# A change to a kernel

A Trainium2 kernel in raw Bass. Each change is traced through the code before it is run; then its result is given, and at the end why.

## The inputs

From the reference program:

~~~python
D_MODEL = 2048
BATCH = 1
SEQ = 256
DEPTH = 1
DEC_BATCH = 8
DEC_SEQ = 1
PAST_LEN = 2048
PAGE_SIZE = 128
N_META = 16
S5_WIDTH = D_MODEL // 2
S5_GROUP_CH = 16
S5_GROUPS = S5_WIDTH // S5_GROUP_CH
S5_STATE = 64
HG_WIDTH = D_MODEL - S5_WIDTH
HG_HEAD_DIM = 128
HG_HEADS = HG_WIDTH // HG_HEAD_DIM
HG_CHUNK = 64
IN_WIDTH = S5_WIDTH + 4 * HG_WIDTH
N_EXPERT_GROUPS = 4
EXPERTS_PER_GROUP = 8
N_EXPERTS = N_EXPERT_GROUPS * EXPERTS_PER_GROUP
EXPERT_TOP_K = 2
EXPERT_HIDDEN = D_MODEL // 4
EPS = 1e-6
kernel_name = "hymba_s5_hgrn2_hmoe_step"
~~~

The reference program's inputs, by name, type and shape:

~~~text
x_prompt: float32 [1, 256, 2048]
x_sample: float32 [8, 1, 2048]
state_s5_re: float32 [1, 8, 64, 64]
state_s5_im: float32 [1, 8, 64, 64]
state_hgrn: float32 [1, 8, 8, 128, 128]
meta_tokens: float32 [16, 2048]
norm_mix: float32 [1, 2048]
w_in: float32 [1, 2048, 5120]
s5_A_re: float32 [1, 64, 64]
s5_A_im: float32 [1, 64, 64]
s5_log_step: float32 [1, 64]
s5_B_re: float32 [1, 64, 64, 16]
s5_B_im: float32 [1, 64, 64, 16]
s5_C_re: float32 [1, 64, 16, 64]
s5_C_im: float32 [1, 64, 16, 64]
s5_D: float32 [1, 1024]
s5_w_glu: float32 [1, 1024, 1024]
s5_b_glu: float32 [1, 1024]
s5_out_gain: float32 [1, 1024]
hg_lb_logits: float32 [2, 1024]
hg_out_gain: float32 [1, 1024]
w_out: float32 [1, 2048, 2048]
norm_ffn: float32 [1, 2048]
w_coarse: float32 [1, 2048, 4]
b_coarse: float32 [1, 4]
w_fine: float32 [1, 2048, 32]
b_fine: float32 [1, 32]
w_gate: float32 [1, 32, 2048, 512]
w_up: float32 [1, 32, 2048, 512]
w_down: float32 [1, 32, 512, 2048]
norm_final: float32 [2048]
~~~

## The kernel

This version passes the check below. Parts that the changes do not touch are left out, as marked.

~~~python
import math
from contextlib import ExitStack
import concourse.bass as bass
from concourse import mybir
F32 = mybir.dt.float32
I32 = mybir.dt.int32
U32 = mybir.dt.uint32
U8 = mybir.dt.uint8
ALU = mybir.AluOpType
ACT = mybir.ActivationFunctionType
AX = mybir.AxisListType
P = 128
# ... lines 13 to 22 left out
    def add(self, ins):
        ins.then_inc(self.sem, 1)
        self.n += 1
    def settle(self):
        self.eng.wait_ge(self.sem, self.n)
    def link(self, ins):
        self.add(ins)
        self.settle()
def hymba_step(nc, t):
    SEQ, D = t["x_prompt"].shape[1:]
    NS = t["x_sample"].shape[0]
    NM = t["meta_tokens"].shape[0]
    TP = NM + SEQ
    T = TP + NS
    TT = [P, P, T - 2 * P]
    KD = D // P
    G5, P5, C5 = t["s5_B_re"].shape[1:]
    W5 = G5 * C5
    N5 = W5 // P
    NJ = G5 * P5 // P
    HG = t["hg_out_gain"].shape[1]
    NH = HG // P
    NE, _, FH = t["w_gate"].shape[1:]
# ... lines 46 to 48 left out
    CB = 256
    CAP = 64
    ROUNDS = -(-T // CAP)
    LAST = TP - 2 * P
    assert D == 2 * W5 == 2 * HG and NE % 2 == 0 and T <= 3 * P and NS == NH and TT[2] == LAST + NS
    ctx = ExitStack()
    with ctx:
        def sb(name, shape, dt=F32):
            return ctx.enter_context(nc.sbuf_tensor(name, shape, dt))
# ... lines 58 to 61 left out
        AR_N = 5 * N5 * T + KD * T + 2 * 33 * NJ + 8536
        arena = sb("arena", [P, AR_N])
        ident = sb("ident", [P, P])
        ones = sb("ones", [P, P])
        upper = sb("upper", [P, P])
        vecs = sb("vecs", [P, 80])
        sc5 = sb("sc5", [P, 6, NJ])
        masks = sb("masks", [P, 8, P], U8)
        eps_col = sb("eps_col", [P, 1])
# ... lines 71 to 77 stand in the diff
                self.base, self.at = base, at
            def __call__(self, *shape):
                n = math.prod(shape)
                v = self.base[:, self.at:self.at + n]
                self.at += n
                if len(shape) > 1:
                    names = "abcd"[:len(shape)]
                    v = v.rearrange(f"p ({' '.join(names)}) -> p {' '.join(names)}",
                                    **{n_: s for n_, s in zip(names, shape)})
                return v
        upair = ring[:, 4:6, :].rearrange("p a n -> p (a n)")
        c = Carver(arena, 0)
        uT, gT = c(N5, T), c(NH, T)
        gT_at, x1_at = N5 * T, c.at
        qT, GT, kT = c(NH, T), c(NH, T), c(NH, T)
        xnT_at = c.at
        xnT = c(KD, T)
        tab_at = c.at
        turn_table = c(2, NJ, 33)
        rest_at = c.at
        c = Carver(arena, rest_at)
# ... lines 99 to 105 stand in the diff
        Craw, CP = [c(N5, P5), c(N5, P5)], [c(N5, 2, P5), c(N5, 2, P5)]
        Btmp = [c(NJ, C5), c(NJ, C5)]
        assert c.at == rest_at + 7168
        Zs, fin = c(2, NS, NJ), c(2, 1 + NS, NJ)
# ... lines 110 to 112 left out
        LW = [TP if b <= 8 else 2 * P for b in LV]
        LO = [sum(LW[:i]) for i in range(len(LV))]
        c = Carver(arena, rest_at)
        QK = [c(sum(LW)), c(sum(LW))]
        att, qG, kG = ([c(TP), c(TP)] for _ in range(3))
        kGt, Sst = ([c(3, P), c(3, P)] for _ in range(2))
        assert c.at <= rest_at + 7168
# ... lines 120 to 126 stand in the diff
        xraw = Carver(arena, x1_at)(3, D)
        c = Carver(upair, 0)
        v_tok = c(3, HG)
        mat_at = c.at
        BT, CT = [c(N5, P), c(N5, P)], [c(N5, P), c(N5, P)]
        v_part = c(4, CB)
        assert c.at <= 2 * SLOT
# ... lines 134 to 139 stand in the diff
        ang_r, ang_n, ang_cos, ang_sin = (c(NJ, 33) for _ in range(4))
        z_tmp = [c(NS, NJ), c(NS, NJ)]
        assert c.at <= 2 * SLOT
        c = Carver(arena, tab_at)
        iI, iJ, iX, iota_i = (c(P).bitcast(I32) for _ in range(4))
        mX, mG, mL = c(P), c(P), c(P)
        c = Carver(arena, x1_at)
        x1, wr = c(3, D), c(KD, NG + NE)
        assert c.at <= xnT_at
# ... lines 149 to 153 left out
        _, xg0, xg1 = c(D), c(D), c(D)
# ... lines 155 to 177 left out
        gmax, fmax = sb("gmax", [P, 3, 8]), sb("fmax", [P, 3, 8])
        gidx, fidx = sb("gidx", [P, 3, 8], U32), sb("fidx", [P, 3, 8], U32)
        extra_i = sb("extra_i", [P, 1], I32)
        idx_tok = [sb(f"idx_tok{i}", [CAP, 1], U32) for i in range(2)]
        idx_dst = [sb(f"idx_dst{i}", [CAP, 1], U32) for i in range(2)]
# ... lines 183 to 188 stand in the diff
            return [sem(n) for n in names.split()]
        x_loaded, vec_loaded, s5_loaded, wr_loaded = sems("x_loaded vec_loaded s5_loaded wr_loaded")
        slot_loaded = [sem(f"slot_loaded{i}") for i in range(6)]
        pool_consts, dve_consts, act_step, dve_step, pool_step = sems("pool_consts dve_consts act_step dve_step pool_step")
        x_rms, xn_made, xt_done, xt_copied, vec_t, vec_copied = sems("x_rms xn_made xt_done xt_copied vec_t vec_copied")
        lb_in, lb_exp = sems("lb_in lb_exp")
        s5_exp_in, s5_exp, s5_sin_in, s5_sin, s5r_ready = sems("s5_exp_in s5_exp s5_sin_in s5_sin s5r_ready")
        par_t, par_copied, ang_ready, table_ready = sems("par_t par_copied ang_ready table_ready")
        mat_ready, mat_t, mat_copied = sems("mat_ready mat_t mat_copied")
        proj_done, proj_read, v_summed, g_done, g_read, silu_done = sems(
            "proj_done proj_read v_summed g_done g_read silu_done")
        bu_done, bu_read, turn_ready, turn_used = sems("bu_done bu_read turn_ready turn_used")
        h_ready, h_used, y_done, y5_ready, fin_copied = sems("h_ready h_used y_done y5_ready fin_copied")
        gelu_done, k_ready, lnf_done, G_ready = sems("gelu_done k_ready lnf_done G_ready")
        diff_ready, exp_ready, qk_ready, att_done, att_read = sems("diff_ready exp_ready qk_ready att_done att_read")
        kgt_done, kgt_copied, st_done, st_ready, o_done, o_copied = sems("kgt_done kgt_copied st_done st_ready o_done o_copied")
# ... lines 205 to 211 stand in the diff
        x_again, out_done, x1_ready = sems("x_again out_done x1_ready")
        r_rms, r_rstd, xn2_ready, xn2_stored, xt2_done, xt2_copied = sems(
            "r_rms r_rstd xn2_ready xn2_stored xt2_done xt2_copied")
        logit_done, sm_in, sm_exp, route_ready, rank_done, lists_ready = sems(
            "logit_done sm_in sm_exp route_ready rank_done lists_ready")
        oh_ready, list_done, idx_ready, tr_done, xgT_ready, wait_carried = sems(
            "oh_ready list_done idx_ready tr_done xgT_ready wait_carried")
        gathered, scattered = ([sem(f"{n}{i}") for i in range(2)] for n in ("gathered", "scattered"))
        gate_up_done, act_ready, h_made, hT_done, hT_ready, down_done, rows_ready, rows_free = sems(
            "gate_up_done act_ready h_made hT_done hT_ready down_done rows_ready rows_free")
        moe_done, gfin_loaded, ysum_done, f_rms, out_ready, out_stored = sems(
            "moe_done gfin_loaded ysum_done f_rms out_ready out_stored")
        yrow_loaded = [sem(f"yrow_loaded{i}") for i in range(2)]
        PART_AT = {"u": 0, "q": W5, "f": W5 + HG, "v": W5 + 2 * HG, "g": W5 + 3 * HG}
        NB = W5 // CB
        STEPS = [(part, m) for part in "ufqv" for m in range(NB)]
        NW, NO = len(STEPS), D // CB
        PRE_SLOTS = 4
        HEAD_BLOCKS = [("g", 0, 2), ("glu", 0, 4), ("g", 1, 4), ("g", 2, 6), ("glu", 1, 8), ("g", 3, 8)]
        G_BLOCK = [NW + i for i, blk in enumerate(HEAD_BLOCKS) if blk[0] == "g"]
        GLU_BLOCK = [NW + i for i, blk in enumerate(HEAD_BLOCKS) if blk[0] == "glu"]
        OUT_AT = NW + len(HEAD_BLOCKS)
# ... lines 234 to 246 stand in the diff
        G_TILE = NJ - NH
        assert STEP_OF[G_TILE] > LN_STEP
        def token_rows(tile):
# ... lines 250 to 254 left out
            return [(0, prompt[2 * P - NM:SEQ]), (LAST, sample)]
# ... lines 256 to 268 left out
        def _(sp):
            def load_gate_up(e, q):
                w = t["w_gate"] if q % 2 == 0 else t["w_up"]
                half = D // 2
# ... lines 273 to 275 left out
            def load_down(e, s):
                half = FH // 2
# ... lines 278 to 280 left out
            def pre_load(n):
                last = n - PRE_SLOTS
                if last >= OUT_AT:
                    sp.wait_ge(out_done, 2 * (last - OUT_AT + 1))
                elif last >= NW:
                    kind, _, used = HEAD_BLOCKS[last - NW]
                    sp.wait_ge(g_done if kind == "g" else glu_done, used)
                elif last >= 0:
                    sp.wait_ge(proj_done, 2 * (last + 1))
# ... lines 290 to 301 left out
            for tile in range(3):
                for at, rows in token_rows(tile):
                    sp.dma_start(xraw[at:at + rows.shape[0], tile, :], rows).then_inc(x_loaded, 16)
            for n in range(NW + PRE_SLOTS):
                pre_load(n)
            def load_S0(b):
                if b >= 3:
                    sp.wait_ge(os_done, b - 2)
                    sp.wait_ge(S0_stored[b % 3], 16 * (b // 3))
                else:
# ... lines 312 to 321 stand in the diff
                if b + 3 < NS:
                    load_S0(b + 3)
                for n in {0: (20,), 2: (22,), 3: (21,), 4: (23,)}.get(b, ()):
                    pre_load(n)
            sp.wait_ge(yT_ready, 2)
            for tile in range(3):
                for at, rows in token_rows(tile):
                    sp.dma_start(x1[at:at + rows.shape[0], tile, :], rows).then_inc(x_again, 16)
            sp.dma_start(wr[:, :, 0:NG], t["w_coarse"][0].rearrange("(k p) n -> p k n", p=P)).then_inc(wr_loaded, 16)
            sp.dma_start(wr[:, :, NG:NG + NE], t["w_fine"][0].rearrange("(k p) n -> p k n", p=P)).then_inc(wr_loaded, 16)
            for n in range(OUT_AT + 2, NPRE):
                pre_load(n)
            for b in range(2):
                sp.wait_ge(S0_stored[b], 16 * len(range(b, NS, 3)))
            for s in (4, 5):
                load_down(0, s)
            for q in range(4):
                sp.wait_ge(out_done, 2 * (NO - 3 + q))
                load_gate_up(0, q)
            def round_loads(R):
                with sp.Fori(1 if is_first(R) else 0, NE) as e:
                    x = e + R * NE
                    for q in range(4):
                        sp.wait_ge(gate_up_done, x * 2 + (q // 2 - 1))
                        load_gate_up(e, q)
                    for s in (4, 5):
                        sp.wait_ge(down_done, x * 2 + (s - 5))
                        load_down(e, s)
            run_rounds(sp, round_loads)
            sp.wait_ge(moe_done, 1)
            sp.dma_start(gfin, t["norm_final"].rearrange("(a n) -> a n", a=1).broadcast_to([P, D])).then_inc(gfin_loaded, 16)
            for tile in range(3):
                if tile == 2:
                    sp.wait_ge(ysum_done, 1)
# ... lines 356 to 360 left out
            for tile in range(3):
                sp.wait_ge(out_ready, tile + 1)
                if tile == 0:
                    sp.dma_start(y[0:P - NM, :], x1[NM:P, 0, :]).then_inc(out_stored, 16)
                elif tile == 1:
                    sp.dma_start(y[P - NM:2 * P - NM, :], x1[:, 1, :]).then_inc(out_stored, 16)
                else:
                    sp.dma_start(y[2 * P - NM:SEQ, :], x1[0:LAST, 2, :]).then_inc(out_stored, 16)
                    sp.dma_start(t["y_sample"][:, 0, :], x1[LAST:LAST + NS, 2, :]).then_inc(out_stored, 16)
            sp.wait_ge(out_stored, 64)
            for b in range(3):
                sp.wait_ge(S0_stored[b], 16 * len(range(b, NS, 3)))
            for b in range(2):
                sp.wait_ge(st_stored[b], 16 * NH // 2)
        @block.scalar
        def _(act):
            for name, at in (("norm_mix", V_MIX), ("norm_ffn", V_FFN), ("s5_D", V_D), ("s5_b_glu", V_BGLU),
                             ("s5_out_gain", V_G5), ("hg_lb_logits", V_LB0), ("hg_out_gain", V_GH)):
                rows = t[name].rearrange("a (k p) -> (a k) p", p=P)
                act.dma_start(vrow[at:at + rows.shape[0], :], rows).then_inc(vec_loaded, 16)
# ... lines 381 to 383 left out
            for z, name in enumerate(("state_s5_re", "state_s5_im")):
                src = t[name][0].rearrange("(h b) (j g) p -> h b j (g p)", g=2, h=2)
                for half in range(2):
                    act.dma_start(h0row[:, z, half, :], src[half].rearrange("b j n -> (b j) n")).then_inc(s5_loaded, 16)
# ... lines 388 to 390 left out
            act.dma_start(bias36[:, 0:NG], t["b_coarse"].broadcast_to([P, NG])).then_inc(wr_loaded, 16)
            act.dma_start(bias36[:, NG:NG + NE], t["b_fine"].broadcast_to([P, NE])).then_inc(wr_loaded, 16)
            step = Chain(act, act_step)
            def token_rms(src, scratch, signal):
# ... lines 395 to 398 left out
                for tile in range(3):
                    n = TT[tile]
                    s = token_stats[0:n, tile:tile + 1]
                    nc.scalar.activation(s, s, ACT.Sqrt, bias=eps_col[0:n, :], scale=1.0 / D).then_inc(signal, 1)
# ... lines 403 to 409 left out
            act.wait_ge(lb_in, 1)
            nc.scalar.activation(lb_tmp[:, 0:2, :], lb_tmp[:, 0:2, :], ACT.Exp).then_inc(lb_exp, 1)
            act.wait_ge(s5_sin_in, 1)
            nc.scalar.activation(r5[0:NJ, 6, :], r5[0:NJ, 4, :], ACT.Sin).then_inc(s5_sin, 1)
            nc.scalar.activation(r5[0:NJ, 7, :], r5[0:NJ, 5, :], ACT.Sin).then_inc(s5_sin, 1)
            for z, ang in ((1, ang_sin), (0, ang_cos)):
                act.wait_ge(ang_ready, 2 - z)
                nc.scalar.activation(turn_table[:, z], ang, ACT.Sin, scale=6.283185).then_inc(table_ready, 1)
            def evac(n, b):
                part, m = STEPS[n]
                unit = 2 * n + b
                act.wait_ge(proj_done, unit + 1)
                bank, i = PB[unit % 4], 2 * m + b
                if part == "u":
                    ins = nc.scalar.activation(uT[:, i, :], bank[:, 0:T], ACT.Copy)
                elif part == "f":
                    ins = nc.scalar.activation(GT[:, i, :], bank[:, 0:T], ACT.Sigmoid)
                elif part == "q":
                    ins = nc.scalar.activation(qT[:, i, :], bank[:, 0:T], ACT.Copy, scale=float(P) ** -0.5)
                elif b == 0:
                    ins = nc.scalar.activation(v_tok[:, 0:2, m * CB:(m + 1) * CB],
                                               bank[:, 0:2 * CB].rearrange("p (a n) -> p a n", a=2), ACT.Copy)
                else:
                    if m:
                        act.wait_ge(v_summed, m)
                    for a in range(4):
                        ins = nc.scalar.activation(v_part[0:TT[2], a, :], bank[32 * a:32 * a + TT[2], 0:CB], ACT.Copy)
# ... lines 437 to 443 stand in the diff
                if STEPS[n] == ("v", 0):
# ... lines 445 to 453 stand in the diff
            keep_last(NJ - 1)
            act.wait_ge(y5_ready, N5)
            nc.scalar.activation(uT, uT, ACT.Gelu_apprx_tanh).then_inc(gelu_done, 1)
            def keep_g(i):
                act.wait_ge(g_done, i + 1)
                nc.scalar.activation(gT[:, i, :], PB[2][:, 0:T], ACT.Copy).then_inc(g_read, 1)
            def exponents(h):
# ... lines 461 to 467 left out
                nc.scalar.activation(qG[b], GT[:, h, 0:TP], ACT.Exp)
                nc.scalar.activation(chunk_decay[b][:, :], GT[:, h, 2 * P - 1:TP:LAST], ACT.Exp)
                for c0, n in CHUNKS:
                    ins = nc.scalar.activation(kG[b][:, c0:c0 + n], GT[:, h, c0:c0 + n], ACT.Exp,
                                               bias=GT[:, h, c0 + n - 1:c0 + n], scale=-1.0)
                ins.then_inc(exp_ready, 1)
            keep_g(0)
            act.wait_ge(fin_copied, NJ)
# ... lines 476 to 487 stand in the diff
                act.wait_ge(o_done, h + 1)
                nc.scalar.activation(kT[:, h, 0:TP], PB[6][:, 0:TP], ACT.Copy).then_inc(o_copied, 1)
            act.wait_ge(g_read, NH)
            nc.scalar.activation(gT, gT, ACT.Silu).then_inc(silu_done, 1)
            act.wait_ge(y5g_ready, 1)
            nc.scalar.activation(sgT, uT, ACT.Square).then_inc(sq_ready, 1)
            act.wait_ge(samp_copied, 1)
            act.wait_ge(o_copied, NH)
            nc.scalar.activation(qT, kT, ACT.Square).then_inc(sq_ready, 1)
            act.wait_ge(ss_done, 1)
            nc.scalar.activation(rms5, PB[3][:, 0:T], ACT.Sqrt, bias=eps_col[:, :], scale=1.0 / W5).then_inc(rt_ready, 1)
            for h in range(NH):
                act.wait_ge(ss_done, h + 2)
                nc.scalar.activation(GT[:, h, :], PB[4 + h % 2][:, 0:T], ACT.Sqrt, bias=eps_col[:, :],
                                     scale=1.0 / P).then_inc(rt_ready, 1)
            for z in range(2):
                act.wait_ge(fin_t, z + 1)
                nc.scalar.activation(fin_rows[0:3 * NJ, z, :, :], PB[z][0:3 * NJ, 0:3 * P].rearrange("p (a n) -> p a n", a=3),
                                     ACT.Copy).then_inc(fin_read, 1)
            act.wait_ge(fin_read, 2)
            for z, (pn, sn) in enumerate((("s5_re_prompt", "s5_re_sample"), ("s5_im_prompt", "s5_im_sample"))):
                act.dma_start(t[pn][0, 0].rearrange("(j g) p -> j (g p)", g=2), fin_rows[0:NJ, z, 0, :]).then_inc(fin_stored, 16)
                rows = t[sn][0].rearrange("b (j g) p -> (b j) (g p)", g=2)
                act.dma_start(rows[0:2 * NJ], fin_rows[NJ:3 * NJ, z, 0, :]).then_inc(fin_stored, 16)
                act.dma_start(rows[2 * NJ:5 * NJ], fin_rows[0:3 * NJ, z, 1, :]).then_inc(fin_stored, 16)
                act.dma_start(rows[5 * NJ:8 * NJ], fin_rows[0:3 * NJ, z, 2, :]).then_inc(fin_stored, 16)
            act.wait_ge(fin_stored, 16 * 8)
            act.wait_ge(x1_ready, 2 * NO)
            act.wait_ge(S0_stored[2], 16 * len(range(2, NS, 3)))
            token_rms(x1, yout[0], r_rms)
            act.wait_ge(r_rstd, 1)
            for tile in range(3):
                n = TT[tile]
                nc.scalar.activation(xn_rows[0:n, tile, :], x1[0:n, tile, :], ACT.Copy,
                                     scale=token_stats[0:n, 3 + tile:4 + tile]).then_inc(xn2_ready, 1)
# ... lines 523 to 528 left out
            nc.scalar.activation(chunk_decay[0][:, :], chunk_decay[0][:, :], ACT.Copy).then_inc(rows_ready, 1)
            def round_act(R):
                with act.Fori(0, NE // 2) as i:
                    for b in range(2):
# ... lines 533 to 536 left out
                        nc.scalar.activation(up[0:CAP, :], PB[b][CAP:P, :], ACT.Copy).then_inc(act_ready, 1)
# ... lines 538 to 544 left out
            for tile in range(3):
# ... lines 546 to 549 left out
                nc.scalar.activation(s, s, ACT.Sqrt, bias=eps_col[0:n, :], scale=1.0 / D).then_inc(f_rms, 1)
        @block.gpsimd
        def _(pool):
# ... lines 553 to 567 left out
            pool.wait_ge(table_ready, 2)
            pool.wait_ge(mat_t, 8)
            for j in range(NJ):
                b = j % 2
                if j >= 2:
                    pool.wait_ge(turn_used, j - 1)
# ... lines 574 to 587 left out
            pool.wait_ge(y5_ready, N5)
            for h in range(NH):
# ... lines 590 to 601 left out
                pool.tensor_tensor(S0[h % 3], S0[h % 3], fs[:, :, h:h + 1].broadcast_to([P, NH, P]), ALU.mult) \
                    .then_inc(S0_decayed, 1)
# ... lines 604 to 635 left out
        def _(pe):
            pe.wait_ge(pool_consts, 4)
            pe.wait_ge(vec_loaded, 16 * 7)
            pe.transpose(PB[7][:, 0:80], vrow[0:80, :], ident[0:80, 0:80]).then_inc(vec_t, 1)
            def transpose_tokens(src, ready, done, copied):
                for tile in range(3):
                    n = TT[tile]
                    pe.wait_ge(ready, tile + 1)
                    for q in range(KD // 4):
# ... lines 645 to 647 left out
                        for a in range(4):
                            k = 4 * q + a
                            ins = pe.transpose(PB[unit % 4][:, a * P:a * P + n], src[0:n, tile, k * P:(k + 1) * P],
                                               ident[0:n, 0:n])
                        ins.then_inc(done, 1)
            transpose_tokens(xraw, xn_made, xt_done, xt_copied)
            def last_tile(bank, lhs, w):
                for k in range(KD):
                    at = 32 * (k % 4)
# ... lines 657 to 663 stand in the diff
                pe.wait_ge(slot_loaded[s], 16 * (n // PRE_SLOTS + 1))
                if n == 0:
                    pe.wait_ge(xt_copied, 12)
                for b in range(2):
                    unit = 2 * n + b
                    if unit >= 4:
                        pe.wait_ge(proj_read, unit - 3)
                    bank = PB[unit % 4]
# ... lines 672 to 692 stand in the diff
                if j % 4 == 0:
                    pe.wait_ge(proj_read, i + 1)
                if j >= 1:
                    pe.wait_ge(bu_read, j)
                else:
                    pe.wait_ge(mat_copied, 8)
                for z in range(2):
                    ins = pe.matmul(PB[4 + z][:, 0:T], BT[z][rows, i, :], uT[rows, i, :], start=True, stop=True)
                ins.then_inc(bu_done, 1)
            def y_of(j):
                i, a = j // 4, j % 4
                pe.wait_ge(h_ready, j + 1)
# ... lines 705 to 711 stand in the diff
                if n == 0:
                    pe.wait_ge(s5r_ready, 1)
                    pe.wait_ge(vec_copied, 1)
                    for q, row in enumerate((3, 5, 8, 9, 6, 7)):
                        ins = pe.transpose(PB[7][:, P + q * NJ:P + (q + 1) * NJ], r5[0:NJ, row, :], ident[0:NJ, 0:NJ])
                    ins.then_inc(par_t, 1)
                    for z in range(2):
                        for half in range(2):
                            at = z * 2 * P + half * P
                            ins = pe.transpose(PB[6][:, at:at + P], h0row[:, z, half, :], ident[:, :])
                    ins.then_inc(par_t, 1)
                else:
                    pe.wait_ge(mat_ready, n)
                    pe.wait_ge(par_copied, 2)
                    for z in range(2):
                        for q in range(2):
                            bank = PB[4 + 2 * z + q]
                            if n == 2:
                                pe.wait_ge(mat_copied, 2 * z + q + 1)
                            for a in range(4):
                                i = 4 * q + a
                                src = BP[z][:, i, :] if n == 1 else CP[z][:, i].rearrange("p a b -> p (a b)")
                                ins = pe.transpose(bank[:, a * P:(a + 1) * P], src, ident[:, :])
# ... lines 735 to 749 stand in the diff
                if ks[0] == 0:
                    pe.wait_ge(slot_loaded[s], 16 * (n // PRE_SLOTS + 1))
                    if i >= 1:
                        pe.wait_ge(glu_read, i)
                for k in ks:
                    ins = pe.matmul(PB[2][:, 0:T], slot(s, KD)[:, k, (i % 2) * P:(i % 2 + 1) * P], xnT[:, k, :],
                                    start=(k == 0), stop=(k == KD - 1))
                if ks[-1] == KD - 1:
# ... lines 758 to 774 stand in the diff
                s = n % PRE_SLOTS
                pe.wait_ge(slot_loaded[s], 16 * (n // PRE_SLOTS + 1))
                for k in range(N5):
                    ins = pe.matmul(PB[2][:, 0:T], slot(s, N5)[:, k, (h % 4) * P:(h % 4 + 1) * P], uT[:, k, :],
                                    start=(k == 0), stop=(k == N5 - 1))
                ins.then_inc(glu_done, 1)
# ... lines 781 to 808 left out
                if h >= 1:
                    pe.wait_ge(o_copied, h)
                for q, (c0, n_) in enumerate(CHUNKS):
                    if q:
                        pe.matmul(PB[6][:, c0:c0 + n_], Sst[b][:, q - 1, :], qG[b][:, c0:c0 + n_], start=True, stop=False)
                    ins = pe.matmul(PB[6][:, c0:c0 + n_], v_tok[0:n_, q, cols], att[b][0:n_, c0:c0 + n_],
# ... lines 815 to 824 stand in the diff
                    ins = pe.transpose(PB[z][0:3 * NJ, a * P:(a + 1) * P], flat[:, a * 3 * NJ:(a + 1) * 3 * NJ], ident[:, :])
                ins.then_inc(fin_t, 1)
            pe.wait_ge(sq_ready, 1)
            for i in range(N5):
                ins = pe.matmul(PB[3][:, 0:T], ones[:, :], sgT[:, i, :], start=(i == 0), stop=(i == N5 - 1))
            ins.then_inc(ss_done, 1)
            pe.wait_ge(sq_ready, 2)
            for h in range(NH):
                if h >= 2:
                    pe.wait_ge(rt_ready, h)
                pe.matmul(PB[4 + h % 2][:, 0:T], ones[:, :], qT[:, h, :], start=True, stop=True).then_inc(ss_done, 1)
# ... lines 836 to 880 left out
            def turn_64(out, rows, waits):
                eye = ident[0:CAP, 0:CAP]
                return pe.matmul(out, rows, eye, start=True, stop=True) if waits else pe.transpose(out, rows, eye)
# ... lines 884 to 887 left out
            def round_pe(R):
# ... lines 889 to 896 left out
                with pe.Fori(0, NE // 2) as i:
                    for b in range(2):
# ... lines 899 to 924 left out
                        for half in range(2):
                            pe.wait_ge(slot_loaded[4 + half], x * 16 + 16)
# ... lines 927 to 936 left out
        def _(dve):
# ... lines 938 to 951 left out
            nc.vector.tensor_copy(vecs[:, :], PB[7][:, 0:80]).then_inc(vec_copied, 1)
# ... lines 953 to 966 left out
            TTo(lb_tmp[:, 1, :], vecs[:, V_LB1:V_LB1 + 8], lb_tmp[:, 2, :], ALU.subtract).then_inc(lb_in, 1)
# ... lines 968 to 1046 left out
            TS(ang_sin, ang_sin, 0.5, -0.5, ALU.min, ALU.max).then_inc(ang_ready, 1)
# ... lines 1048 to 1050 left out
            TS(ang_cos, ang_cos, 0.5, -0.5, ALU.min, ALU.max).then_inc(ang_ready, 1)
            fr, fi = (sc5[:, q, :].unsqueeze(2).broadcast_to([P, NJ, C5]) for q in (4, 5))
            for z in range(2):
# ... lines 1054 to 1057 left out
                for g in range(2):
                    rows = slice(64 * g, 64 * g + 64)
# ... lines 1060 to 1066 left out
            dve.wait_ge(table_ready, 2)
# ... lines 1068 to 1073 left out
            def make_k(h):
                dve.wait_ge(proj_read, 4 * NB)
                step.link(TS(GT[:, h, :], GT[:, h, :], one_minus_lb[:, h:h + 1], lb[:, h:h + 1], ALU.mult, ALU.add))
                step.add(nc.vector.tensor_copy(fs[:, h, :], GT[:, h, TP:T]))
                TS(kT[:, h, :], GT[:, h, :], -1.0, 1.0, ALU.mult, ALU.add).then_inc(k_ready, 1)
            def sum_ln_f(h):
                dve.wait_ge(lnf_done, 1)
                for c0, n in CHUNKS:
                    ins = nc.vector.tensor_tensor_scan(GT[:, h, c0:c0 + n], ones[:, 0:1].broadcast_to([P, n]),
                                                       GT[:, h, c0:c0 + n], 0.0, ALU.mult, ALU.add)
                ins.then_inc(G_ready, 1)
            def add_v_parts(n):
                m = STEPS[n][1]
                dve.wait_ge(proj_read, 2 * n + 2)
                v = v_part[0:TT[2]]
                step.link(TTo(v[:, 0:2, :], v[:, 0:2, :], v[:, 2:4, :], ALU.add))
# ... lines 1090 to 1110 stand in the diff
                for z in range(2):
                    step.add(nc.vector.tensor_tensor_scan(Gs[:, z], sc5[:, 0, j:j + 1].broadcast_to([P, TP]), Wt[:, z], 0.0,
                                                          ALU.mult, ALU.add))
                step.settle()
                step.add(TTo(M1[:, 0], Gs[:, 0], cos, ALU.mult))
                step.add(TTo(M1[:, 1], Gs[:, 1], cos, ALU.mult))
# ... lines 1117 to 1127 stand in the diff
                    make_k(j - F_TILE)
                if j >= G_TILE:
                    sum_ln_f(j - G_TILE)
                n = STEP_OF[j] - 1
                if STEPS[n][0] == "v" and STEP_OF[j - 1] == n:
# ... lines 1133 to 1139 stand in the diff
            step.settle()
            for h in range(NH):
                b = h % 2
                dve.wait_ge(exp_ready, h + 1)
                for l, B in enumerate(LV):
                    o = QK[b][:, LO[l]:LO[l] + LW[l]].rearrange("p (n two b) -> p n two b", two=2, b=B)
                    for side, src in ((0, kT), (1, qT)):
                        s = src[:, h, 0:LW[l]].rearrange("p (n two b) -> p n two b", two=2, b=B)
# ... lines 1148 to 1159 stand in the diff
                for l in range(8):
                    u = 8 * h + l
                    dve.wait_ge(att_done, u + 1)
# ... lines 1163 to 1165 left out
                    ins = nc.vector.copy_predicated(att[b][:, 0:2 * P].rearrange("p (a n) -> p a n", a=2),
                                                    masks[:, l, :].unsqueeze(1).broadcast_to([P, 2, P]),
# ... lines 1168 to 1175 left out
                for q in range(3):
                    part = PB[3][:, q * P:(q + 1) * P]
                    if q == 0:
                        ins = nc.vector.tensor_copy(Sst[b][:, 0, :], part)
                    else:
# ... lines 1181 to 1190 stand in the diff
            for i in range(N5):
                ins = STT(uT[:, i, :], uT[:, i, :], vecs[:, V_G5 + i:V_G5 + i + 1], rms5, ALU.mult, ALU.mult)
            ins.then_inc(yT_ready, 1)
            dve.wait_ge(rt_ready, 1 + NH)
            step.link(nc.vector.reciprocal(GT, GT))
            for h in range(NH):
                step.add(STT(kT[:, h, :], kT[:, h, :], vecs[:, V_GH + h:V_GH + h + 1], GT[:, h, :], ALU.mult, ALU.mult))
            step.settle()
            dve.wait_ge(silu_done, 1)
            TTo(gT, gT, kT, ALU.mult).then_inc(yT_ready, 1)
# ... lines 1201 to 1216 left out
            nc.vector.reciprocal(token_stats[0:TT[2], 5:6], token_stats[0:TT[2], 2:3]).then_inc(r_rstd, 1)
# ... lines 1218 to 1233 left out
            TTo(e8, lg[:, :, 0:NG], gmax[:, :, 0:1].broadcast_to([P, 3, NG]), ALU.subtract).then_inc(sm_in, 1)
# ... lines 1235 to 1251 left out
            TTo(dv, fmax[:, :, 1], fmax[:, :, 0], ALU.subtract).then_inc(sm_in, 1)
# ... lines 1253 to 1292 left out
            def places(e):
                TTo(oh[:, :, :], rankm[:, :, bass.ds(e, 1)].broadcast_to([P, 3, CAP]),
                    slotid.unsqueeze(1).broadcast_to([P, 3, CAP]), ALU.is_equal).then_inc(oh_ready, 1)
# ... lines 1296 to 1370 left out
~~~

## The check

Each version is built for the chip and then run in the instruction-level simulator with its race detector on. The run must end, and the outputs must be finite and agree with the reference within bounds. A version can fail by a data race, a semaphore race, a deadlock, NaN or inf, wrong values, a read of memory that it has not written, or a refusal by the build. The simulator fills memory that was never written with NaN and refuses most reads of bytes that still belong to an earlier tile. The race detector takes semaphore waits and drains, with what follows from them, as order. Queue order serves between TensorE's matmuls and transposes, except in the row-tile case below; on another engine it does not order a compute instruction's write after an earlier compute instruction's read, whatever the distance. It also counts as data races, when nothing orders them, two engines on one PSUM bank and 32-partition quadrant, reads included; two matmuls from different row tiles of one tiling mode into one bank and quadrant; and two Pool instructions in which different Q7 cores both read or both write the same 16 partitions, the cores being counted from each operand's start partition. A wait on an engine's compute instruction covers its earlier compute instructions. Most reads of SBUF or PSUM bytes last written under another tensor's name are refused, padding included.

## Change 1, to the kernel above

~~~diff
--- before.py
+++ after.py
@@ -71,7 +71,7 @@
         token_stats = sb("token_stats", [P, 8])
         lb, one_minus_lb, lb_tmp = sb("lb", [P, NH]), sb("one_minus_lb", [P, NH]), sb("lb_tmp", [P, 3, NH])
         parity = sb("parity", [P, 3])
-        fs, ks, qs = (sb(n, [P, NH, NS]) for n in ("f_samples", "k_samples", "q_samples"))
+        fs, ks = (sb(n, [P, NH, NS]) for n in ("f_samples", "k_samples"))
         chunk_decay = [sb(f"chunk_decay{i}", [P, 2]) for i in range(2)]
         class Carver:
             def __init__(self, base, at):
@@ -99,7 +99,8 @@
         turn = [c(2, TP), c(2, TP)]
         turn_tmp = [c(2, TP), c(2, TP)]
         M1, M2, Wt, Gs = c(2, TP), c(2, TP), c(2, TP), c(2, TP)
-        Hst = [c(2, T), c(2, T)]
+        NHST = 3
+        Hst = [c(2, T) for _ in range(NHST)]
         assert c.at <= rest_at + 7168
         c = Carver(arena, rest_at)
         Braw, BP = [c(NJ, C5), c(NJ, C5)], [c(N5, P), c(N5, P)]
@@ -120,7 +121,8 @@
         c = Carver(arena, tab_at)
         S0_last, vk = c(NH, P), c(NH, P)
         assert c.at <= rest_at
-        fin_rows = Carver(arena, xnT_at)(2, 3, P)
+        c = Carver(arena, xnT_at)
+        fin_rows, o_rows = c(2, 3, P), c(2, P)
         c = Carver(arena, gT_at)
         vrow, h0row, r5 = c(P), c(2, 2, P), c(12, P)
         assert c.at <= x1_at
@@ -134,6 +136,7 @@
         c = Carver(upair, mat_at)
         sgT = c(N5, T)
         S0 = [c(NH, P), c(NH, P), S0_last]
+        q_own = c(NH, NS, NS)
         assert c.at <= 2 * SLOT
         c = Carver(upair, 0)
         xsq = c(D)
@@ -183,6 +186,7 @@
         gcol = [sb(f"gcol{i}", [CAP, 1]) for i in range(2)]
         PB = [ctx.enter_context(nc.psum_tensor(f"bank{i}", [P, 512], F32)) for i in range(8)]
         xn_dram = nc.dram_tensor("xn_rows", [T, D], F32, kind="Internal").ap()
+        v_dram = nc.dram_tensor("v_samples", [NS, HG], F32, kind="Internal").ap()
         y_dram = nc.dram_tensor("expert_rows", [2 * T, D], F32, kind="Internal").ap()
         V_MIX, V_FFN, V_D, V_BGLU, V_G5, V_LB0, V_LB1, V_GH = 0, KD, 32, 40, 48, 56, 64, 72
         def sems(names):
@@ -205,7 +209,8 @@
         S0_loaded = [sem(f"S0_loaded{i}") for i in range(3)]
         S0_stored = [sem(f"S0_stored{i}") for i in range(3)]
         st_stored = [sem(f"st_stored{i}") for i in range(2)]
-        S0_decayed, vb_done, S1_ready, os_done, samp_copied = sems("S0_decayed vb_done S1_ready os_done samp_copied")
+        S0_decayed, v_stored, v_spread, S1_ready, os_done = sems("S0_decayed v_stored v_spread S1_ready os_done")
+        os_copied, os_turned, samp_copied = sems("os_copied os_turned samp_copied")
         glu_done, glu_read, y5g_ready, sq_ready, ss_done, rt_ready, yT_ready = sems(
             "glu_done glu_read y5g_ready sq_ready ss_done rt_ready yT_ready")
         fin_t, fin_read, fin_stored = sems("fin_t fin_read fin_stored")
@@ -234,13 +239,16 @@
         NPRE = OUT_AT + NO
         FILLS = [len(range(s, NPRE, PRE_SLOTS)) for s in range(4)] + [0, 0]
         MOE_SLOT = (2, 3, 0, 1)
-        QUARTERS = 4
+        EIGHTHS = 8
         S5_TILES = {}
         for j in range(NJ):
-            at = QUARTERS * NB + j * QUARTERS * (NW - NB) // NJ
-            S5_TILES[divmod(at, QUARTERS)] = j
+            at = EIGHTHS * NB + j * EIGHTHS * (NW - NB) // NJ
+            S5_TILES[divmod(at, EIGHTHS)] = j
         STEP_OF = {j: n for (n, _), j in S5_TILES.items()}
         assert len(S5_TILES) == NJ
+        def half_tiles(n, b):
+            per_half = EIGHTHS if STEPS[n][0] == "v" else EIGHTHS // 2
+            return [S5_TILES[n, q] for q in range(b * per_half, min((b + 1) * per_half, EIGHTHS)) if (n, q) in S5_TILES]
         CHUNKS = ((0, P), (P, P), (2 * P, LAST))
         F_TILE = min(j for j in range(NJ) if STEPS[STEP_OF[j]][0] == "q") + 1
         LN_STEP = STEP_OF[F_TILE + NH - 1] + 1
@@ -312,10 +320,21 @@
                     sp.wait_ge(y5_ready, N5)
                     sp.wait_ge(v_summed, NB)
                 sp.dma_start(S0[b % 3], t["state_hgrn"][0, b].rearrange("h k v -> k h v")).then_inc(S0_loaded[b % 3], 16)
-            for b in range(3):
-                load_S0(b)
+            def spread_v(b):
+                if b:
+                    sp.wait_ge(S1_ready, b)
+                sp.dma_start(vk, v_dram[b:b + 1, :].broadcast_to([P, HG])).then_inc(v_spread, 16)
+            sp.wait_ge(v_summed, NB)
+            sp.dma_start(v_dram, v_tok[LAST:TT[2], 2, :]).then_inc(v_stored, 16)
+            load_S0(0)
+            sp.wait_ge(v_stored, 16)
+            spread_v(0)
+            load_S0(1)
+            load_S0(2)
             for b in range(NS):
                 sp.wait_ge(S1_ready, b + 1)
+                if b + 1 < NS:
+                    spread_v(b + 1)
                 sp.dma_start(t["hgrn_sample"][0, b].rearrange("h k v -> k h v"), S0[b % 3]).then_inc(S0_stored[b % 3], 16)
                 sp.wait_ge(st_ready, 3 * (b + 1))
                 sp.dma_start(t["hgrn_prompt"][0, 0, b], Sst[b % 2][:, 2, :]).then_inc(st_stored[b % 2], 16)
@@ -437,7 +456,7 @@
                 ins.then_inc(proj_read, 1)
             def keep_last(j):
                 act.wait_ge(h_ready, j + 1)
-                nc.scalar.activation(fin[:, :, :, j], Hst[j % 2][:, :, TP - 1:T], ACT.Copy).then_inc(fin_copied, 1)
+                nc.scalar.activation(fin[:, :, :, j], Hst[j % NHST][:, :, TP - 1:T], ACT.Copy).then_inc(fin_copied, 1)
             for n in range(NW):
                 if STEPS[n] == ("f", 0):
                     act.wait_ge(xt_done, 12)
@@ -445,9 +464,9 @@
                     act.wait_ge(mat_copied, 8)
                 for b in range(2):
                     evac(n, b)
-                    for q in (2 * b, 2 * b + 1):
-                        if S5_TILES.get((n, q), 0) >= 1:
-                            keep_last(S5_TILES[n, q] - 1)
+                    for j in half_tiles(n, b):
+                        if j >= 1:
+                            keep_last(j - 1)
                 if n == LN_STEP:
                     act.wait_ge(k_ready, NH)
                     nc.scalar.activation(GT, GT, ACT.Ln).then_inc(lnf_done, 1)
@@ -476,12 +495,12 @@
             exponents(0)
             for h in range(NH):
                 b = h % 2
+                act.wait_ge(glu_done, h + 1)
+                nc.scalar.activation(sgT[:, h, :], PB[2][:, 0:T], ACT.Sigmoid,
+                                     bias=vecs[:, V_BGLU + h:V_BGLU + h + 1]).then_inc(glu_read, 1)
                 act.wait_ge(kgt_done, h + 1)
                 nc.scalar.activation(kGt[b][:, 0:2, :], PB[7][:, 0:2 * P].rearrange("p (a n) -> p a n", a=2), ACT.Copy)
                 nc.scalar.activation(kGt[b][0:LAST, 2, :], PB[7][0:LAST, 2 * P:3 * P], ACT.Copy).then_inc(kgt_copied, 1)
-                act.wait_ge(glu_done, h + 1)
-                nc.scalar.activation(sgT[:, h, :], PB[2][:, 0:T], ACT.Sigmoid,
-                                     bias=vecs[:, V_BGLU + h:V_BGLU + h + 1]).then_inc(glu_read, 1)
                 if h + 1 < NH:
                     exponents(h + 1)
                     keep_g(h + 1)
@@ -657,7 +676,7 @@
                     ins = pe.matmul(bank[at:at + TT[2], 0:CB], lhs[k][:, 2 * P:T], w[:, k, :], start=(k < 4), stop=(k >= KD - 4),
                                     tile_position=(0, at))
                 return ins
-            def project(n, quarter_work):
+            def project(n, eighth_work):
                 part, _ = STEPS[n]
                 s = n % PRE_SLOTS
                 w = slot(s, KD)
@@ -672,21 +691,19 @@
                     if part == "v" and b == 0:
                         for tile in range(2):
                             for k in range(KD):
+                                if k % 4 == 0:
+                                    eighth_work(tile * 4 + k // 4)
                                 ins = pe.matmul(bank[:, tile * CB:(tile + 1) * CB], xnT[:, k, tile * P:(tile + 1) * P],
                                                 w[:, k, :], start=(k == 0), stop=(k == KD - 1))
-                            if tile == 0:
-                                quarter_work(0)
                     elif part == "v":
-                        quarter_work(2)
                         ins = last_tile(bank, [xnT[:, k] for k in range(KD)], w)
                     else:
                         for k in range(KD):
+                            if k % 4 == 0:
+                                eighth_work(b * 4 + k // 4)
                             ins = pe.matmul(bank[:, 0:T], w[:, k, b * P:(b + 1) * P], xnT[:, k, :],
                                             start=(k == 0), stop=(k == KD - 1))
-                            if k == KD // 2 - 1:
-                                quarter_work(2 * b)
                     ins.then_inc(proj_done, 1)
-                    quarter_work(2 * b + 1)
             def bu(j):
                 i, a = j // 4, j % 4
                 rows = slice(32 * a, 32 * a + 32)
@@ -705,7 +722,7 @@
                 if a == 0 and i >= 1:
                     pe.wait_ge(y5_ready, i)
                 for z in range(2):
-                    ins = pe.matmul(PB[6][32 * a:32 * a + 32, 0:T], CT[z][:, i, 32 * a:32 * a + 32], Hst[j % 2][:, z, :],
+                    ins = pe.matmul(PB[6][32 * a:32 * a + 32, 0:T], CT[z][:, i, 32 * a:32 * a + 32], Hst[j % NHST][:, z, :],
                                     start=(z == 0), stop=(z == 1))
                 ins.then_inc(h_used, 1)
             def parameters(n):
@@ -735,15 +752,15 @@
                             ins.then_inc(mat_t, 1)
             for n in range(NW):
                 def between(q):
+                    if q == 0 and 2 <= n <= 4:
+                        parameters(n - 2)
                     if (n, q) in S5_TILES:
                         j = S5_TILES[n, q]
                         bu(j)
-                        if j >= 1:
-                            y_of(j - 1)
-                    elif q == QUARTERS - 1 and 1 <= n <= 3:
-                        parameters(n - 1)
+                        if j >= 2:
+                            y_of(j - 2)
                 project(n, between)
-            y_of(NJ - 1)
+            y_of(NJ - 2)
             def project_g(i, ks):
                 n = G_BLOCK[i // 2]
                 s = n % PRE_SLOTS
@@ -758,17 +775,12 @@
                     ins.then_inc(g_done, 1)
             pe.wait_ge(proj_read, 2 * NW)
             project_g(0, range(KD))
+            y_of(NJ - 1)
             pe.wait_ge(y5_ready, N5)
             pe.wait_ge(v_summed, NB)
             for h in range(NH):
                 b = h % 2
                 cols = slice(h * P, (h + 1) * P)
-                if h >= 1:
-                    pe.wait_ge(S1_ready, h)
-                for z in range(2):
-                    ins = pe.matmul(PB[z][:, :], ident[0:TT[2], LAST + h:LAST + h + 1].broadcast_to([TT[2], P]),
-                                    v_tok[0:TT[2], 2, z * 512:(z + 1) * 512], start=True, stop=True)
-                ins.then_inc(vb_done, 1)
                 pe.wait_ge(gelu_done, 1)
                 pe.wait_ge(g_read, h + 1)
                 n = GLU_BLOCK[h // 4]
@@ -815,10 +827,17 @@
                                     start=(q == 0), stop=True)
                 ins.then_inc(o_done, 1)
                 pe.wait_ge(S1_ready, h + 1)
-                for hd in range(NH):
-                    at = 3 * P + hd * NS + h
-                    ins = pe.matmul(PB[7][:, at:at + 1], S0[h % 3][:, hd, :], qs[:, hd, h:h + 1], start=True, stop=True)
+                for half in range(2):
+                    for a in range(4):
+                        ins = pe.matmul(PB[half][32 * a:32 * a + NS, 0:P], q_own[:, 4 * half + a, h, :],
+                                        S0[h % 3][:, 4 * half + a, :], start=(h == 0), stop=(h == NS - 1),
+                                        tile_position=(0, 32 * a))
                 ins.then_inc(os_done, 1)
+            pe.wait_ge(os_copied, 1)
+            for hd in range(NH):
+                rows = slice(32 * (hd % 4), 32 * (hd % 4) + NS)
+                ins = pe.transpose(PB[7][:, hd * NS:(hd + 1) * NS], o_rows[rows, hd // 4, :], ident[rows, rows])
+            ins.then_inc(os_turned, 1)
             for z in range(2):
                 flat = fin[:, z].rearrange("p a b -> p (a b)")
                 for a in range(3):
@@ -1090,21 +1109,22 @@
                 TTo(v_tok[0:TT[2], 2, m * CB:(m + 1) * CB], v[:, 0, :], v[:, 1, :], ALU.add).then_inc(v_summed, 1)
             for j in range(NJ):
                 b = j % 2
+                hst = Hst[j % NHST]
                 re, im = PB[4], PB[5]
                 cos, sin = turn[b][:, 0], turn[b][:, 1]
                 dve.wait_ge(bu_done, j + 1)
                 dve.wait_ge(turn_ready, j + 1)
-                if j >= 2:
-                    dve.wait_ge(h_used, j - 1)
-                    dve.wait_ge(fin_copied, j - 1)
+                if j >= NHST:
+                    dve.wait_ge(h_used, j - NHST + 1)
+                    dve.wait_ge(fin_copied, j - NHST + 1)
                 if j >= 1:
                     dve.wait_ge(h_ready, j)
                 step.add(TTo(M1[:, 0], re[:, 0:TP], cos, ALU.mult))
                 step.add(TTo(M1[:, 1], im[:, 0:TP], cos, ALU.mult))
                 step.add(TTo(M2[:, 0], im[:, 0:TP], sin, ALU.mult))
                 step.add(TTo(M2[:, 1], re[:, 0:TP], sin, ALU.mult))
-                step.add(TTo(Hst[b][:, 0, TP:T], re[:, TP:T], Zs[:, 0, :, j], ALU.add))
-                TTo(Hst[b][:, 1, TP:T], im[:, TP:T], Zs[:, 1, :, j], ALU.add).then_inc(bu_read, 1)
+                step.add(TTo(hst[:, 0, TP:T], re[:, TP:T], Zs[:, 0, :, j], ALU.add))
+                TTo(hst[:, 1, TP:T], im[:, TP:T], Zs[:, 1, :, j], ALU.add).then_inc(bu_read, 1)
                 step.settle()
                 step.add(TTo(Wt[:, 0], M1[:, 0], M2[:, 0], ALU.add))
                 step.link(TTo(Wt[:, 1], M1[:, 1], M2[:, 1], ALU.subtract))
@@ -1117,11 +1137,10 @@
                 step.add(TTo(M2[:, 0], Gs[:, 1], sin, ALU.mult))
                 step.add(TTo(M2[:, 1], Gs[:, 0], sin, ALU.mult))
                 step.settle()
-                TTo(Hst[b][:, 0, 0:TP], M1[:, 0], M2[:, 0], ALU.subtract).then_inc(turn_used, 1)
-                TTo(Hst[b][:, 1, 0:TP], M1[:, 1], M2[:, 1], ALU.add).then_inc(h_ready, 1)
-                if j % 4 == 3:
-                    i = j // 4
-                    dve.wait_ge(h_used, j + 1)
+                TTo(hst[:, 0, 0:TP], M1[:, 0], M2[:, 0], ALU.subtract).then_inc(turn_used, 1)
+                TTo(hst[:, 1, 0:TP], M1[:, 1], M2[:, 1], ALU.add).then_inc(h_ready, 1)
+                for i in ((j - 5) // 4,) if j % 4 == 1 and j > 1 else (N5 - 1,) if j == NJ - 1 else ():
+                    dve.wait_ge(h_used, 4 * i + 4)
                     STT(uT[:, i, :], uT[:, i, :], vecs[:, V_D + i:V_D + i + 1], PB[6][:, 0:T], ALU.mult, ALU.add) \
                         .then_inc(y5_ready, 1)
                 if F_TILE <= j < F_TILE + NH:
@@ -1133,7 +1152,11 @@
                     add_v_parts(n)
             add_v_parts(NW - 1)
             step.add(nc.vector.tensor_copy(ks[:, :, :], kT[:, :, TP:T]))
-            step.add(nc.vector.tensor_copy(qs[:, :, :], qT[:, :, TP:T]))
+            dve.wait_ge(y5_ready, N5)
+            dve.wait_ge(v_summed, NB)
+            step.link(nc.vector.memset(q_own, 0.0))
+            for b in range(NS):
+                step.add(nc.vector.tensor_copy(q_own[:, :, b, b:b + 1], qT[:, :, TP + b:TP + b + 1]))
             dve.wait_ge(fin_copied, NJ)
             for b in range(2):
                 step.add(nc.vector.memset(att[b], 0.0))
@@ -1148,12 +1171,8 @@
                         TTo(o[:, :, side, :], o[:, :, side, :], s[:, :, side, :], ALU.mult)
                 TTo(qG[b], qG[b], qT[:, h, 0:TP], ALU.mult)
                 TTo(kG[b], kG[b], kT[:, h, 0:TP], ALU.mult).then_inc(qk_ready, 1)
-                dve.wait_ge(vb_done, h + 1)
-                if h >= 1:
-                    dve.wait_ge(S1_ready, h)
-                for z in range(2):
-                    step.add(TTo(vk[:, 4 * z:4 * z + 4, :], PB[z][:, :].rearrange("p (a n) -> p a n", a=4),
-                                 ks[:, 4 * z:4 * z + 4, h:h + 1].broadcast_to([P, 4, P]), ALU.mult))
+                dve.wait_ge(v_spread, 16 * (h + 1))
+                step.add(TTo(vk, vk, ks[:, :, h:h + 1].broadcast_to([P, NH, P]), ALU.mult))
                 step.settle()
                 dve.wait_ge(S0_decayed, h + 1)
                 TTo(S0[h % 3], S0[h % 3], vk, ALU.add).then_inc(S1_ready, 1)
@@ -1181,10 +1200,19 @@
                         dve.wait_ge(st_ready, 3 * h + q)
                         ins = STT(Sst[b][:, q, :], Sst[b][:, q - 1, :], chunk_decay[b][:, q - 1:q], part, ALU.mult, ALU.add)
                     ins.then_inc(st_ready, 1)
+            dve.wait_ge(os_done, NS)
+            for half in range(2):
+                for a in range(4):
+                    rows = slice(32 * a, 32 * a + NS)
+                    ins = nc.vector.tensor_copy(o_rows[rows, half, :], PB[half][rows, 0:P])
+                    if 4 * half + a == NH - 1:
+                        ins.then_inc(os_copied, 1)
+                    else:
+                        step.add(ins)
             dve.wait_ge(glu_read, NH)
             TTo(uT, uT, sgT, ALU.mult).then_inc(y5g_ready, 1)
-            dve.wait_ge(os_done, NS)
-            nc.vector.tensor_copy(kT[:, :, TP:T], PB[7][:, 3 * P:3 * P + NH * NS].rearrange("p (h b) -> p h b", h=NH)) \
+            dve.wait_ge(os_turned, 1)
+            nc.vector.tensor_copy(kT[:, :, TP:T], PB[7][:, 0:NH * NS].rearrange("p (h b) -> p h b", h=NH)) \
                 .then_inc(samp_copied, 1)
             dve.wait_ge(rt_ready, 1)
             step.link(nc.vector.reciprocal(rms5, rms5))
~~~

### Trace

1. The hunks in order.
 - `qs` is dropped.
 - `Hst` grows from two to three buffers (`NHST`).
 - `o_rows` joins `fin_rows` at `xnT_at`.
 - `q_own` is carved in `upair`.
 - `v_dram` is new.
 - `vb_done` goes; `v_stored`, `v_spread`, `os_copied`, `os_turned` arrive.
 - Tile slots go from quarters to eighths, with `half_tiles`.
 - SP stores the sample rows of v and spreads them into `vk`.
 - ACT `keep_last` indexes mod 3; its tile loop uses `half_tiles`; the sigmoid moves ahead of the kGt copies.
 - PE calls `eighth_work` before each group of four k; `y_of` lags by two; `parameters` shifts by one step; the PB[0]/PB[1] broadcast of v goes.
 - PE accumulates sample outputs in PB[0]/PB[1], then transposes `o_rows` into PB[7].
 - DVE delays y5, builds `q_own`, multiplies `vk` in place, copies `o_rows`, and reads PB[7] columns 0:64.

2. Sizes: T=280, TP=272, LAST=16, TT[2]=24, NJ=32, NH=NS=8, N5=8. The S5 carve is 1056+1056+2112+1680 = 5904, below 7168. `Hst[2]` covers 5344..5904 from `rest_at`, over CP[1] (5120..6144). Does its first write, at j=2, meet a transpose of CP? DVE waits `bu_done` 3, and PE's first `bu` follows `pe.wait_ge(mat_copied, 8)`. It closes there.

3. `q_own` takes 512 words: 3072 + 2240 + 2048 + 512 = 7872 words from the start of `upair`. The exact `SLOT` is on a left-out line, but KD×CB = 4096 would give 8192, and v_part already ends at 8192 within the same assertion. `q_own` (7360..7872) lies on v_part, and `dve.wait_ge(v_summed, NB)` precedes the memset. `step.link` settles the memset before the eight copies, and `step.settle()` after the vk product precedes the `S1_ready` on which PE waits. The bytes are written before they are read.

4. Schedule: at = 32+3j. j=0 is (4,0), j=11 is (8,1), j=27,28,29 are (14,1),(14,4),(14,7), j=30 is (15,2) and j=31 is (15,5). Could the larger lag deadlock? First trips: at n=4, q=0 `between` runs `parameters(2)` and then `bu(0)`. At j=5 PE runs `bu(5)`, `y_of(3)`; DVE j=5 then waits `h_used` 4, which `y_of(3)` gives. `y_of(4)` at j=6 waits `y5_ready` 1, given at the end of DVE j=5. Middle: DVE j=29 waits `h_used` 28 from `y_of(27)`, issued at j=29 after `bu(29)`. `bu(29)` needs `bu_read` 29 from DVE j=28, whose `fin_copied` 26 comes from `keep_last(25)` in step 13.

5. Last trip: DVE j=31 waits `h_used` 32, and `y_of(31)` stands behind `proj_read` 32 and `project_g(0, ...)`. ACT's `evac(15,1)` needs `v_summed` 3. `add_v_parts(14)`, the third, runs at the end of DVE j=30, since STEP_OF[30]=15 and STEP_OF[29]=14. ACT also passes `keep_last(30)` on `h_ready` 31, and `h_ready` 32 precedes the wait for `h_used` 32. No cycle is found.

6. Do the `Hst` buffers get overwritten early? DVE j=3 waits `h_used` 1 and `fin_copied` 1, so `y_of(0)` and `keep_last(0)` are past; j=31 waits 29 of each, releasing tile 28, in the same buffer (31 mod 3 = 28 mod 3 = 1). The counts fit three slots.

7. `vk`: SP stores v_tok rows 16:24 after `v_summed` 4, waits `v_stored` 16, then spreads row 0. DVE waits `v_spread` 16(h+1). The next spread waits `S1_ready` b, incremented by the instruction that reads vk last. Only one spread is in flight, so 16(h+1) has one meaning. The first spread follows `y5_ready` 8 in `load_S0(0)`, by which time the turn table's uses have passed through `turn_ready`. One point stays open: the destination is [128,8,128] and the source [128,1024], with equal element counts. Whether the builder demands equal ranks is not shown.

8. Sample accumulation: the stationary operand `q_own[:, hd, h, :]` is 128×8 and `S0` is 128×128, so the output is 8 rows at partition 32a. The position `(0, 32 * a)` varies only the column tile, and the four outputs are in different quadrants. With start only at h=0 and zero columns for other samples, row h gains q·S for sample h. The Trainium skill's PSUM page makes the start flag clear a bank and the quadrants written, so the neighbouring groups survive. The earlier evacuations of PB[0]/PB[1] are covered by `pe.wait_ge(proj_read, 2 * NW)`.

9. DVE copies after `os_done` 8, from quadrant-aligned partitions. `os_copied` on the last copy covers the earlier seven, and PE waits for it before both the transposes and the `fin` transposes into PB[0]/PB[1]. `o_rows` sits 768 words into xnT, whose 4480 words hold it.

10. The transposes back:
`rows = slice(32 * (hd % 4), 32 * (hd % 4) + NS)`
`pe.transpose(PB[7][:, hd * NS:(hd + 1) * NS], o_rows[rows, hd // 4, :], ident[rows, rows])`.
Each has eight contraction rows. For hd=0 they are partitions 0..7, hd=1 32..39, hd=2 64..71, hd=3 96..103; hd=4 returns to 0. The Trainium skill's TensorE page takes the row part of the tile position from the operands' start partition, so these are row tiles 0, 32, 64, 96 of one mode: 32 rows by 128 columns.

11. Is the output kept apart? Every transpose writes all 128 partitions of PB[7], at columns 0:8, 8:16, 16:24 and so on. One bank, all four quadrants. Disjoint columns do not help: the Trainium skill's PSUM page says different row tiles may not access one bank together, software must order them, and measured such writes raise a collision. Queue order does not serve across row tiles under this check.

12. Is there a wait between them? The loop body has only `rows = ...` and the transpose; `os_copied` is waited once before the loop, and `os_turned` is incremented once after it. Nothing orders hd=0 with hd=1. By contrast, `bu`, also on 32-row tiles, has `pe.wait_ge(bu_read, j)` between tiles, and its two matmuls go to separate banks. The removed code wrote these columns with full 128-row contractions, so this hazard is new. The order is missing on every schedule.

13. The rest: the sigmoid's move ahead of the kGt copies reorders ACT only; PE's glu and kgt order is partly in left-out lines. DVE reads PB[7] after `os_turned`, and ACT's square of kT waits `samp_copied`.

14. Weighing: the S5 lag, three Hst slots, vk exchange and accumulation close. The rank difference in step 7 is undecided and ranks below. The certain fault is the run of transposes from four row tiles into PB[7] with no wait between them. The forecast is a data race reported at the second of these transposes.

Verdict before the run: it fails with a data race (chance of passing: 9 in 100).

### Result

The version deadlocked.

~~~text
DeadlockException: Deadlock detected!
simulate(): machine quiescent with 21 timeline(s) still parked — deadlock:
  core 0 I-1604: parked on SemWait { wait: SyncWait { sync_type: semaphore, id: 136, ant_name: Some("proj_read"), wait_mode: sem_ge_imm, wait_value: Some(1), wait_reg: None }, receive_overhead_ns: 12 }
  core 0 I-361: parked on SemWait { wait: SyncWait { sync_type: semaphore, id: 130, ant_name: Some("ang_ready"), wait_mode: sem_ge_imm, wait_value: Some(1), wait_reg: None }, receive_overhead_ns: 8 }
  core 0 I-4414: parked on SemWait { wait: SyncWait { sync_type: semaphore, id: 128, ant_name: Some("par_t"), wait_mode: sem_ge_imm, wait_value: Some(2), wait_reg: None }, receive_overhead_ns: 7 }
[cut]
~~~

## Trying a fix

The three parked waits form a ring. `proj_read` for 1 is PE's `pe.wait_ge(proj_read, unit - 3)` at unit 4, the first half of step 2. The increment comes from ACT's `evac(0, 0)`, but ACT is still at `act.wait_ge(ang_ready, 2 - z)` with z=1, before its evacuation loop. `ang_ready` comes from DVE, and the wait for `par_t` 2 is likely DVE's, in left-out lines before the angles. Only `parameters(0)` raises `par_t`. The change moved it from the end of step 1 to `between(0)` of step 2, which `project` calls after the `proj_read` wait. The repair can issue it before that wait. A call ahead of `project(n, between)` does so, and also frees `parameters(1)` and `parameters(2)` from the waits for units 6 and 8, while the S5 tiles keep their eighths.

~~~diff
--- before.py
+++ after.py
@@ -753,6 +753,4 @@
             for n in range(NW):
                 def between(q):
-                    if q == 0 and 2 <= n <= 4:
-                        parameters(n - 2)
                     if (n, q) in S5_TILES:
                         j = S5_TILES[n, q]
@@ -760,4 +758,6 @@
                         if j >= 2:
                             y_of(j - 2)
+                if 2 <= n <= 4:
+                    parameters(n - 2)
                 project(n, between)
             y_of(NJ - 2)
~~~

PE now raises `par_t` twice after units 0 to 3, which need no `proj_read`; DVE can give `ang_ready`, ACT can evacuate, and unit 4 gets its count. The three calls regain their old order, and `parameters(2)` still precedes `bu(0)`. No count or space changes. The main risk is the fault of steps 10 to 12, hidden until now: the `o_rows` transposes from four row tiles into PB[7] stay unordered, so a data race there is the likelier outcome. Chance of passing: 30 in 100.

The patched version failed with a data race.

~~~text
PsumBankConflict: PSUM bank conflict (core 0): PE WRITE(bank7) and the earlier PE WRITE(bank7) both use PSUM bank 7, partitions 0-31, and nothing orders them: the earlier instruction is PE instruction #1308 and engine PE is only synchronized with PE instructions through #1307. PSUM collision: two Tensor Engine matmuls from different row tiles (stationary operands at SBUF partitions 0 and 32, tiling mode 32x128) write the same PSUM bank quadrant (partitions 0-127 and 0-127) without ordering. The PE array runs different row tiles of one tiling mode concurrently; on trn2 this is NRT error 1004 (PSUM_COLLISION) at 4 or more fp32 columns per matmul and silently wrong sums at 1-2 columns. Order the two with a semaphore wait, or put them on different banks. (neuron-cc's scheduler fences such pairs, in a pass concourse does not run; Tile serializes the accesses to each PSUM bank.)
[cut]
~~~

### A second try, on top of the first

The first try's cause held: the deadlock is gone, and the fault that it hid, named in steps 10 to 12, now shows. The message sets PE's write to bank 7 against PE instruction #1308, while PE is synchronized only through #1307. Its stationary operands start at partitions 0 and 32, as `o_rows[rows, hd // 4, :]` does for hd=0 and hd=1, and both outputs cover partitions 0-127 of `PB[7]`. Every later neighbour differs too, hd=3 to hd=4 going from 96 back to 0. Each transpose therefore needs a wait on the one before it. Let all eight raise `os_turned` and let hd wait for hd; DVE must then wait for NH, since 1 would cover only the first. Spreading four row tiles over four banks would need more free banks and split DVE's copy. `bu` already waits on `bu_read`.

~~~diff
--- before.py
+++ after.py
@@ -837,6 +837,7 @@
             for hd in range(NH):
                 rows = slice(32 * (hd % 4), 32 * (hd % 4) + NS)
-                ins = pe.transpose(PB[7][:, hd * NS:(hd + 1) * NS], o_rows[rows, hd // 4, :], ident[rows, rows])
-            ins.then_inc(os_turned, 1)
+                if hd:
+                    pe.wait_ge(os_turned, hd)
+                pe.transpose(PB[7][:, hd * NS:(hd + 1) * NS], o_rows[rows, hd // 4, :], ident[rows, rows]).then_inc(os_turned, 1)
             for z in range(2):
                 flat = fin[:, z].rearrange("p a b -> p (a b)")
@@ -1212,5 +1213,5 @@
             dve.wait_ge(glu_read, NH)
             TTo(uT, uT, sgT, ALU.mult).then_inc(y5g_ready, 1)
-            dve.wait_ge(os_turned, 1)
+            dve.wait_ge(os_turned, NH)
             nc.vector.tensor_copy(kT[:, :, TP:T], PB[7][:, 0:NH * NS].rearrange("p (h b) -> p h b", h=NH)) \
                 .then_inc(samp_copied, 1)
~~~

The wait for hd is met by the hd transposes already issued, so no ring can form, and every adjacent pair from different row tiles is ordered. The last count is 8, equal to NH, so DVE reads all 64 columns only after all eight writes. No space is added. The run ended at this conflict, so a later fault in the DVE copy or the last stages could still be hidden; the traced orders there close, which makes a pass likely. Chance of passing: 84 in 100.

The patched version passed the check.

The run confirms that the deadlock and the bank conflict are gone, though the patched version was not run on a chip. The seven waits cure the conflict. The first patch was run alone and ended the deadlock; the second was not tested without the first. "would need more free banks" is not shown: `PB[6]` is free after `o_copied` reaches NH, and `PB[4]` and `PB[5]` likely are too. That DVE waits on `par_t` before it gives `ang_ready` rested on left-out lines; the first patch, which only moved the `parameters` calls, bears it out.

## Why change 1 failed

The first rule comes from the code and the message: a wait ends only if its increments can be issued without it.

In the kernel before the change, `q == QUARTERS - 1` at n=1 ran after unit 3, and units 0 to 3 need no `proj_read`. A chip would hang too: the Trainium skill's hang page names an unsatisfiable set of semaphore waits as a cause.

The second rule is in the check and in the Trainium skill's PSUM page: different row tiles of one tiling mode may not write one bank and quadrant unordered. Before the change, full 128-row contractions wrote the sample outputs.

The trace in hindsight. Step 4 began at n=4 with `parameters(2)` and never visited n=2, where `parameters(0)` now first runs; step 5 then wrote "No cycle is found". The move was taken as harmless. Printed code pointed the other way: the angles lie in [P, NJ, 33], while `r5` is NJ rows that `parameters(0)` transposes, so `ang_ready` likely depends on `par_t`.

Steps 10 to 12 named a second fault, the transposes from four row tiles into PB[7]. The deadlock came first, so step 14 had the wrong first failure, but once it was repaired the run met this conflict at the pair that step 12 names. Step 12 is loose on one point: the removed matmuls wrote columns 384 to 447 of PB[7], not the columns 0 to 63 that the transposes write.

Step 2 miscounted. With TP=272 the parts are 1088, 1088, 2176 and 1680, so the carve ends at 6032 and `Hst[2]` covers 5472..6032. That is still below 7168 and still over CP[1], so the step's conclusion stands.

To carry over. When work is moved later on one engine's queue, check which waits now stand in front of it, and whether the engine that must satisfy them is itself waiting for what the moved work produces. Begin at the first trip of the moved work.
